# Rescheduling of the late modulation steps, their put-off PSUM evacuations and the weight splits around the output projection and the first MLP up-projection groups

A Trainium2 kernel in Tile, reviewed for correctness before it was run.

## The reference

~~~python
import jax, jax.numpy as jnp
from jax import lax
import numpy as np
D_MODEL = 2048
BATCH = 1
SEQ = 256
DEPTH = 1
CTX_LEN = 256
GRID_W = 64
HEAD_DIM = 64
N_Q_HEADS = D_MODEL // (2 * HEAD_DIM)
N_KV_HEADS = N_Q_HEADS // 4
ATTN_WIDTH = N_Q_HEADS * HEAD_DIM
KV_WIDTH = N_KV_HEADS * HEAD_DIM
POOL_WINDOWS = (2, 4, 8, 16)
POOL_GROUPS = len(POOL_WINDOWS)
POOL_WIDTH = D_MODEL - ATTN_WIDTH
POOL_GROUP_DIM = POOL_WIDTH // POOL_GROUPS
MIX_WIDTH = ATTN_WIDTH + POOL_WIDTH
IN_WIDTH = ATTN_WIDTH + 2 * KV_WIDTH + POOL_WIDTH
D_FF = 4 * D_MODEL
WINDOW = 128
BLOCK = 128
ROPE_BASE = 10000.0
N_MOD = 6
EPS = 1e-6
NEG_INF = -1e30
kernel_name = "hymba_style_window_gqa_pool_diffusion_block"
def rms_norm(x, w):
    xf = x.astype(jnp.float32)
    y = xf * lax.rsqrt(jnp.mean(xf * xf, axis=-1, keepdims=True) + EPS)
    return (y * w.astype(jnp.float32)).astype(x.dtype)
def ada_modulation(cond, w, b):
    m = jax.nn.silu(cond) @ w + b
    return jnp.split(m[..., None, :], N_MOD, axis=-1)
def modulate(h, shift, scale):
    return h * (1.0 + scale) + shift
def split_projection(p):
    B, L, _ = p.shape
    q, k, v, u = jnp.split(p, [ATTN_WIDTH, ATTN_WIDTH + KV_WIDTH, ATTN_WIDTH + 2 * KV_WIDTH], axis=-1)
    return (q.reshape(B, L, N_Q_HEADS, HEAD_DIM), k.reshape(B, L, N_KV_HEADS, HEAD_DIM),
            v.reshape(B, L, N_KV_HEADS, HEAD_DIM), u)
def axial_positions(seq_len):
    rows = seq_len // GRID_W
    row = jnp.broadcast_to(jnp.arange(rows)[:, None], (rows, GRID_W)).reshape(-1)
    col = jnp.broadcast_to(jnp.arange(GRID_W)[None, :], (rows, GRID_W)).reshape(-1)
    return row, col
def rope_2d(x, row, col):
    half = HEAD_DIM // 2
    inv_freq = ROPE_BASE ** (-jnp.arange(0, half, 2, dtype=jnp.float32) / half)
    def rot(xa, pos):
        ang = pos.astype(jnp.float32)[:, None] * inv_freq[None, :]
        cos = jnp.cos(ang)[None, :, None, :]
        sin = jnp.sin(ang)[None, :, None, :]
        x1, x2 = jnp.split(xa, 2, axis=-1)
        return jnp.concatenate([x1 * cos - x2 * sin, x1 * sin + x2 * cos], axis=-1)
    xf = x.astype(jnp.float32)
    out = jnp.concatenate([rot(xf[..., :half], row), rot(xf[..., half:], col)], axis=-1)
    return out.astype(x.dtype)
def latent_window_attention(q, k, v, k_ctx, v_ctx, sink):
    B, L, H, D = q.shape
    G = H // N_KV_HEADS
    nb = L // BLOCK
    scale = HEAD_DIM ** -0.5
    qb = q.reshape(B, nb, BLOCK, N_KV_HEADS, G, D)
    pad = ((0, 0), (BLOCK, BLOCK), (0, 0), (0, 0))
    kp = jnp.pad(k, pad).reshape(B, nb + 2, BLOCK, N_KV_HEADS, D)
    vp = jnp.pad(v, pad).reshape(B, nb + 2, BLOCK, N_KV_HEADS, D)
    kb = jnp.concatenate([kp[:, :-2], kp[:, 1:-1], kp[:, 2:]], axis=2)
    vb = jnp.concatenate([vp[:, :-2], vp[:, 1:-1], vp[:, 2:]], axis=2)
    s_win = jnp.einsum('bnqhgd,bnkhd->bhgnqk', qb, kb).astype(jnp.float32) * scale
    blk = jnp.arange(nb)[:, None, None] * BLOCK
    qpos = blk + jnp.arange(BLOCK)[None, :, None]
    kpos = blk - BLOCK + jnp.arange(3 * BLOCK)[None, None, :]
    valid = (jnp.abs(qpos - kpos) <= WINDOW) & (kpos >= 0) & (kpos < L)
    s_win = jnp.where(valid, s_win, NEG_INF)
    s_ctx = jnp.einsum('bnqhgd,bchd->bhgnqc', qb, k_ctx).astype(jnp.float32) * scale
    s_sink = jnp.broadcast_to(sink.astype(jnp.float32).reshape(N_KV_HEADS, G)[None, :, :, None, None, None],
                              s_win.shape[:-1] + (1,))
    p = jax.nn.softmax(jnp.concatenate([s_win, s_ctx, s_sink], axis=-1), axis=-1)
    n_win = 3 * BLOCK
    n_ctx = k_ctx.shape[1]
    p_win = p[..., :n_win].astype(v.dtype)
    p_ctx = p[..., n_win:n_win + n_ctx].astype(v.dtype)
    out = (jnp.einsum('bhgnqk,bnkhd->bnqhgd', p_win, vb)
           + jnp.einsum('bhgnqc,bchd->bnqhgd', p_ctx, v_ctx))
    return out.reshape(B, L, H * D)
def context_attention(q, k, v, sink):
    B, C, H, D = q.shape
    G = H // N_KV_HEADS
    qg = q.reshape(B, C, N_KV_HEADS, G, D)
    s = jnp.einsum('bqhgd,bkhd->bhgqk', qg, k).astype(jnp.float32) * (HEAD_DIM ** -0.5)
    s_sink = jnp.broadcast_to(sink.astype(jnp.float32).reshape(N_KV_HEADS, G)[None, :, :, None, None],
                              s.shape[:-1] + (1,))
    p = jax.nn.softmax(jnp.concatenate([s, s_sink], axis=-1), axis=-1)[..., :C].astype(v.dtype)
    out = jnp.einsum('bhgqk,bkhd->bqhgd', p, v)
    return out.reshape(B, C, H * D)
def multiscale_pool(u, pool_w, pool_scale):
    B, L, _ = u.shape
    uf = u.astype(jnp.float32)
    csum = jnp.pad(jnp.cumsum(uf, axis=1), ((0, 0), (1, 0), (0, 0)))
    t = jnp.arange(L)
    outs = []
    for g, w in enumerate(POOL_WINDOWS):
        lo = jnp.clip(t - w // 2, 0, L)
        hi = jnp.clip(t - w // 2 + w, 0, L)
        cs = csum[..., g * POOL_GROUP_DIM:(g + 1) * POOL_GROUP_DIM]
        mean = (cs[:, hi] - cs[:, lo]) / (hi - lo).astype(jnp.float32)[None, :, None]
        outs.append(mean - uf[..., g * POOL_GROUP_DIM:(g + 1) * POOL_GROUP_DIM])
    pooled = jnp.stack(outs, axis=2)
    mixed = jnp.einsum('blgc,gcd->blgd', pooled, pool_w.astype(jnp.float32)).reshape(B, L, POOL_WIDTH)
    return (mixed * pool_scale.astype(jnp.float32)).astype(u.dtype)
def squared_relu_mlp(h, w_up, w_down):
    return jnp.square(jax.nn.relu(h @ w_up)) @ w_down
def setup_inputs(seed: int = 0) -> dict:
    key = jax.random.key(seed)
    ks = jax.random.split(key, 18)
    f32 = jnp.float32
    nrm = lambda k, shape, s: jax.random.normal(k, shape, f32) * s
    return {
        "x": nrm(ks[0], (BATCH, SEQ, D_MODEL), 1.0),
        "c": nrm(ks[1], (BATCH, D_MODEL), 1.0),
        "ctx": nrm(ks[2], (BATCH, CTX_LEN, D_MODEL), 1.0),
        "c_ctx": nrm(ks[3], (D_MODEL,), 1.0),
        "norm_attn_w": 1.0 + nrm(ks[4], (DEPTH, D_MODEL), 0.02),
        "norm_mlp_w": 1.0 + nrm(ks[5], (DEPTH, D_MODEL), 0.02),
        "w_ada": nrm(ks[6], (DEPTH, D_MODEL, N_MOD * D_MODEL), 0.5 * D_MODEL ** -0.5),
        "b_ada": nrm(ks[7], (DEPTH, N_MOD * D_MODEL), 0.02),
        "w_in": nrm(ks[8], (DEPTH, D_MODEL, IN_WIDTH), D_MODEL ** -0.5),
        "attn_sink": nrm(ks[9], (DEPTH, N_Q_HEADS), 1.0),
        "pool_w": nrm(ks[10], (DEPTH, POOL_GROUPS, POOL_GROUP_DIM, POOL_GROUP_DIM), POOL_GROUP_DIM ** -0.5),
        "pool_scale": 1.0 + nrm(ks[11], (DEPTH, POOL_WIDTH), 0.1),
        "w_out": nrm(ks[12], (DEPTH, MIX_WIDTH, D_MODEL), MIX_WIDTH ** -0.5),
        "w_mlp_up": nrm(ks[13], (DEPTH, D_MODEL, D_FF), D_MODEL ** -0.5),
        "w_mlp_down": nrm(ks[14], (DEPTH, D_FF, D_MODEL), D_FF ** -0.5),
        "final_norm_w": 1.0 + nrm(ks[15], (D_MODEL,), 0.02),
    }
def reference(x, c, ctx, c_ctx, norm_attn_w, norm_mlp_w, w_ada, b_ada, w_in, attn_sink,
              pool_w, pool_scale, w_out, w_mlp_up, w_mlp_down, final_norm_w):
    seq_len = x.shape[1]
    row, col = axial_positions(seq_len)
    for layer in range(DEPTH):
        sh_a, sc_a, g_a, sh_m, sc_m, g_m = ada_modulation(c, w_ada[layer], b_ada[layer])
        csh_a, csc_a, cg_a, csh_m, csc_m, cg_m = ada_modulation(c_ctx, w_ada[layer], b_ada[layer])
        h = modulate(rms_norm(x, norm_attn_w[layer]), sh_a, sc_a)
        hc = modulate(rms_norm(ctx, norm_attn_w[layer]), csh_a, csc_a)
        q, k, v, u = split_projection(h @ w_in[layer])
        qc, kc, vc, uc = split_projection(hc @ w_in[layer])
        q = rope_2d(q, row, col)
        k = rope_2d(k, row, col)
        attn = latent_window_attention(q, k, v, kc, vc, attn_sink[layer])
        pool = multiscale_pool(u, pool_w[layer], pool_scale[layer])
        x = x + g_a * (jnp.concatenate([attn, pool], axis=-1) @ w_out[layer])
        hm = modulate(rms_norm(x, norm_mlp_w[layer]), sh_m, sc_m)
        x = x + g_m * squared_relu_mlp(hm, w_mlp_up[layer], w_mlp_down[layer])
        if layer < DEPTH - 1:
            attn_c = context_attention(qc, kc, vc, attn_sink[layer])
            pool_c = multiscale_pool(uc, pool_w[layer], pool_scale[layer])
            ctx = ctx + cg_a * (jnp.concatenate([attn_c, pool_c], axis=-1) @ w_out[layer])
            hcm = modulate(rms_norm(ctx, norm_mlp_w[layer]), csh_m, csc_m)
            ctx = ctx + cg_m * squared_relu_mlp(hcm, w_mlp_up[layer], w_mlp_down[layer])
    return rms_norm(x, final_norm_w)
_drawn_inputs = setup_inputs
def setup_inputs(seed=0):
    import zlib
    import numpy as np
    out = dict(_drawn_inputs(seed))
    spreads = {}
    factors = {'ctx': 3.62,
     'norm_attn_w': 8.0,
     'norm_mlp_w': 5.816,
     'attn_sink': 8.0,
     'pool_scale': 2.756,
     'final_norm_w': 2.762}
    for name, (base, spread) in spreads.items():
        noise = np.random.default_rng([zlib.crc32(name.encode()), seed]).standard_normal(out[name].shape)
        drawn = base * np.exp(spread * noise) if base else spread * noise
        out[name] = __import__('jax').numpy.asarray(drawn.astype(out[name].dtype))
    for name, factor in factors.items():
        out[name] = (out[name] * factor).astype(out[name].dtype)
    return out
~~~

## The kernel before

This version passed the check below.

Parts that the change does not touch are left out, as marked.

~~~python
from contextlib import ExitStack
import concourse.bass as bass
import concourse.tile as tile
from concourse import mybir
from concourse.masks import make_identity
from concourse._compat import with_exitstack
F32 = mybir.dt.float32
F32R = mybir.dt.float32r
I32 = mybir.dt.int32
AF = mybir.ActivationFunctionType
ALU = mybir.AluOpType
AX = mybir.AxisListType
P = 128
D = 2048
KC = 16
T = 256
NF = 8192
EPS = 1e-6
POOL_WINDOWS = (2, 4, 8, 16)
PAD = 8
MASKED = -1e30
N_RAW = 5
N_HALF = 6
N_AHEAD = 6
ADA_LATE = (
    ("m", 0, "pe"), ("m", 1, "pe"),
    ("g", 0, "pe"), ("g", 1, "pe"), ("g", 2, "pe"), ("g", 3, "pe"),
    ("m", 2, "dve"), ("m", 3, "dve"), ("m", 4, "dve"), ("m", 5, "pe"), ("m", 6, "dve"), ("m", 7, "dve"),
)
LATE_STEPS = [(i, kg) for i in range(12) for kg in range(4)]
LATE_STEPS[35:40] = LATE_STEPS[36:40] + LATE_STEPS[35:36]
LATE_IN = 4
LATE_ATTN = 20
LATE_OUT = (0, 1, 1, 1) * 3 + (0, 1, 1, 0)
LATE_NORM = 4
LATE_UP = (2,) + (1,) * 7 + (0,) * 4
OUT_ORDER = (0, 1, 2, 3)
IN_GROUPS = ((0, 2), (2, 2), (4, 4), (8, 4), (12, 4))
def gap(pool, n, name="gap"):
    pool.tile([P, n // 4], F32, tag=name, name=name, bufs=1)
class WeightStream:
    def __init__(self, nc, pool):
        self.nc, self.pool = nc, pool
        self.items, self.raw, self.split = [], {}, {}
        self.halves, self.n_load, self.n_half, self.n_used, self.pos = [], 0, 0, 0, 0
        self.hold, self.last = True, ()
    def add(self, kind, *loads, halves=2):
        if kind == "w":
            self.halves += [(len(self.items), h) for h in range(halves)]
        self.items.append((kind, loads, halves))
    def load_to(self, n):
        while self.n_load < min(n, len(self.items)):
            i = self.n_load
            t = self.pool.tile([P, 4, 512], F32, tag="raw", name="raw", bufs=N_RAW)
            for view, src in self.items[i][1]:
# ... lines 56 to 58 left out
    def split_to(self, n):
        nc = self.nc
        while self.n_half < min(n, len(self.halves)) and not self.hold:
            i, h = self.halves[self.n_half]
            if i >= self.n_load:
                break
            raw = self.raw[i][:, 2 * h : 2 * h + 2, :]
            hi = self.pool.tile([P, 2, 512], F32R, tag="hi", name="hi", bufs=N_HALF)
            lo = self.pool.tile([P, 2, 512], F32R, tag="lo", name="lo", bufs=N_HALF)
            up = nc.scalar.copy(hi, raw)
            low = nc.vector.tensor_tensor(lo, raw, hi.bitcast(F32), ALU.subtract)
            self.last = (up.ins, low.ins)
            self.split[i, h] = (hi, lo)
            self.n_half += 1
    def next(self, kind):
        i = self.pos
        assert self.items[i][0] == kind, (i, self.items[i][0], kind)
        self.pos += 1
        self.load_to(i + N_RAW)
        self.split_to(self.n_used + N_AHEAD)
        raw = self.raw.pop(i)
        if kind != "w":
            return raw
        n = self.items[i][2]
        self.n_used += n
        halves = [self.split.pop((i, h)) for h in range(n)]
        def parts(j, cols=slice(0, 512)):
            hi, lo = halves[j // 2]
            return hi[:, j % 2, cols], lo[:, j % 2, cols]
        return parts
@with_exitstack
def kernel_body(
# ... lines 91 to 95 left out
):
# ... lines 97 to 99 left out
    const = ctx.enter_context(tc.tile_pool(name="const", bufs=1, side="left"))
    wp = ctx.enter_context(tc.tile_pool(name="wp", bufs=1, side="left"))
    psum = ctx.enter_context(tc.tile_pool(name="psum", bufs=8, space=bass.MemoryType.PSUM))
    def bank(name="ps"):
        return psum.tile([P, 512], F32, tag="ps", name=name)
    S = WeightStream(nc, wp)
# ... lines 106 to 110 left out
    SH_A, SC_A, G_A, SH_M, SC_M, G_M = (i * D for i in range(6))
    def add_w(src):
        S.add("w", (lambda t: t, src))
    def add_ada(col, kg):
        S.add("ada", (lambda t: t, w_ada_v[:, 4 * kg : 4 * kg + 4, col : col + 512]))
    def group_ops(g, pairs):
        k0, n = IN_GROUPS[g]
        prod = [("kv", g, m) for m in range(4)]
        prod += [("qu", g, t, m) for t in range(4 * n // 4 if n == 4 else 2) for m in range(2 if n == 4 else 4)]
        if g == 0:
            prod = prod[4:8] + [("ctx",)] + prod[8:] + prod[:4]
        ada = [op for c in pairs for op in [("ada", c, kg) for kg in range(4)] + [("mod", c)]]
        ops, done = [], 0
        for i, op in enumerate(prod):
            ops.append(op)
            upto = min(len(ada), -(-len(ada) * (i + 1) // 11))
            ops += ada[done:upto]
            done = upto
        return ops
    in_ops = group_ops(0, [1]) + group_ops(1, [2, 3]) + group_ops(2, [4, 5]) + group_ops(3, [6, 7])
    last = group_ops(4, [])
    late = [(*ADA_LATE[i][:2], kg) for i, kg in LATE_STEPS]
    def add_ada_pair(c_, kg, scale, shift):
        ks = slice(4 * kg, 4 * kg + 4)
        S.add("ada", *((lambda t, o=o: t[:, :, o : o + 256], w_ada_v[:, ks, col + 256 * c_ : col + 256 * c_ + 256])
                       for o, col in ((0, scale), (256, shift))))
    def add_in(op):
        if op[0] == "ada":
            add_ada_pair(op[1], op[2], SC_A, SH_A)
        elif op[0] in ("kv", "qu") and op[-1] == 0:
            k0, n = IN_GROUPS[op[1]]
            if op[0] == "kv":
                S.add("w", (lambda t: t[:, 0:n, :], w_in_v[:, k0 : k0 + n, 1024:1536]), halves=n // 2)
            elif n == 4:
                col = (0, 512, 1536, 2048)[op[2]]
                add_w(w_in_v[:, k0 : k0 + 4, col : col + 512])
            else:
                col = (0, 1536)[op[2]]
                S.add("w", (lambda t: t.rearrange("p (k n) c -> p k (n c)", n=2), w_in_v[:, k0 : k0 + 2, col : col + 1024]))
        elif op[0] == "late":
            what, j, kg = late.pop(0)
            if what == "g":
                add_ada(G_A + 512 * j, kg)
            else:
                add_ada_pair(j, kg, SC_M, SH_M)
        elif op[0] == "pool":
            S.add("w", (lambda t: t.rearrange("p k (c d) -> p (k c) d", d=T), pool_w[0].rearrange("g (c p) d -> p (g c) d", p=P)))
    for kg in range(4):
        add_in(("ada", 0, kg))
    for op in in_ops:
        add_in(op)
    last_q, last_u = last[:8], last[8:]
    for i in range(LATE_IN):
        last_q.insert(3 + 2 * i, ("late",))
    attn_ops = []
    for i in range(4):
        attn_ops += last_u[2 * i : 2 * i + 2] + [("late",)] + [("mean", j) for j in ([0, 1] if i == 1 else [2, 3] if i == 3 else [])]
    n = 10
    attn_ops += [("mixb",)] + [("late",)] * (n - 4) + [("pool",)]
    for i in range(LATE_ATTN - n):
        if i < 4:
            attn_ops.append(("pools", i))
        attn_ops.append(("late",))
        if i < 4:
            attn_ops.append(("poolp", i))
    for op in last_q + attn_ops:
        add_in(op)
    for dg in range(4):
        for kg in OUT_ORDER:
            add_w(w_out_v[:, 4 * kg : 4 * kg + 4, 512 * dg : 512 * dg + 512])
            for _ in range(LATE_OUT[4 * dg + kg]):
                add_in(("late",))
    def add_up(f, kg):
        add_w(w_up_v[:, 4 * kg : 4 * kg + 4, 512 * f : 512 * f + 512])
    def add_down(b):
        for dg in range(4):
# ... lines 187 to 189 left out
            if b < 4:
                add_ada(G_M + 512 * b, dg)
    for _ in range(LATE_NORM):
        add_in(("late",))
    for i in range(12):
        add_up(i % 3, i // 3)
        for _ in range(LATE_UP[i]):
            add_in(("late",))
    assert not late
    add_down(0)
    for f in range(3, 16):
# ... lines 201 to 204 left out
    ident = const.tile([P, P], F32, name="ident")
    make_identity(nc, ident)
    ones = const.tile([P, P], F32, name="ones")
    nc.gpsimd.memset(ones, 1.0)
    selb = const.tile([P, P], F32, name="selb")
    sel = const.tile([P, 2], F32, name="sel")
    cols = const.tile([P, P], F32, name="cols")
    bcol = const.tile([P, P], F32, name="bcol")
    c_sil = const.tile([P, KC, 32], F32, name="c_sil")
    def rstd(pool, ss, n, rest=EPS):
        nv = pool.tile([P, n], F32, tag="rs_v", name="rs_v", bufs=2)
        y = pool.tile([P, n], F32, tag="rs_y", name="rs_y", bufs=2)
        u = pool.tile([P, n], F32, tag="rs_u", name="rs_u", bufs=2)
# ... lines 218 to 228 left out
        return y
    def mm3(ps, a, b, first, last):
        nc.tensor.matmul(ps, a[0], b[0], start=first, stop=False, skip_group_check=True)
        nc.tensor.matmul(ps, a[0], b[1], start=False, stop=False, skip_group_check=True)
        nc.tensor.matmul(ps, a[1], b[0], start=False, stop=last, skip_group_check=True)
    def ada_pe(finish):
        box = {}
        def step(kg):
# ... lines 237 to 245 left out
            if kg == 3:
                box["e"] = const.tile([P, 512], F32, tag="ada_e", name="ada_e", bufs=1)
                nc.scalar.copy(box["e"], ps)
        return [lambda kg=kg: step(kg) for kg in range(4)] + [lambda: finish(box["e"])]
    def ada_dve(finish):
        box = {}
        def step(kg):
            raw = S.next("ada")
            for j in range(4):
                sc = c_sil[:, 4 * kg + j, 0:1]
                if kg == 0 and j == 0:
                    box["e"] = mp.tile([P, 512], F32, tag="ada_v", name="ada_v", bufs=1)
# ... lines 258 to 260 left out
        return [lambda kg=kg: step(kg) for kg in range(4)] + [lambda: finish(box["e"])]
    def ada_cols(e, weights):
        ps = bank("ps_adac")
        for j in range(4):
            nc.tensor.matmul(ps[:, 2 * j : 2 * j + 2], e[:, 128 * j : 128 * j + 128], weights, start=True, stop=True)
        return ps[:, 0:8].rearrange("p (j s) -> p j s", s=2)
    def ada_scale(dst, ps, bc, wc):
        nc.vector.tensor_tensor(dst, ps, bc.unsqueeze(2).broadcast_to(list(ps.shape)), ALU.add)
        nc.vector.scalar_tensor_tensor(dst, dst, 1.0, wc.unsqueeze(2).broadcast_to(list(ps.shape)), ALU.add, ALU.mult)
    def ada_shift(dst, ps, bc):
        nc.vector.tensor_tensor(dst, ps, bc.unsqueeze(2).broadcast_to(list(ps.shape)), ALU.add)
    acc_es, hpa_es, hpb_es, st_es, xn_es = (ExitStack() for _ in range(5))
    accp = acc_es.enter_context(tc.tile_pool(name="accp", bufs=1, side="right", reuse_waits="tile"))
    hpa = hpa_es.enter_context(tc.tile_pool(name="hpa", bufs=1, side="right", reuse_waits="tile"))
    stp = st_es.enter_context(tc.tile_pool(name="stp", bufs=1, side="right", reuse_waits="tile"))
    xnp = xn_es.enter_context(tc.tile_pool(name="xnp", bufs=1, side="left", reuse_waits="tile"))
    vec = xnp.tile([P, P], F32, name="vec")
    brow = xnp.tile([P, P], F32, name="brow")
# ... lines 279 to 285 left out
    for i, src in enumerate((x[0:P], x[P:T], xc[0:P], xc[P:T])):
        t = xnp.tile([P, D], F32, name=f"xnat{i}")
# ... lines 288 to 302 left out
    am_a = const.tile([P, KC, 2], F32, name="am_a")
    sm_a = const.tile([P, KC, 2], F32, name="sm_a")
    def ada_attn(c_):
        k = slice(2 * c_, 2 * c_ + 2)
        def finish(e):
            ps = ada_cols(e, sel)
            ada_scale(am_a[:, k], ps[:, 0:2], bcol[:, 16 + 2 * c_ : 18 + 2 * c_], cols[:, 32 + 2 * c_ : 34 + 2 * c_])
            ada_shift(sm_a[:, k], ps[:, 2:4], bcol[:, k])
        return ada_pe(finish)
    xT = [stp.tile([P, 4, 512], F32, name=f"xT{g}") for g in range(4)]
    adas = {0: ada_attn(0)}
    def normalize(i):
        ss4 = stp.tile([P, 4], F32, tag="ss4", name="ss4", bufs=2)
        ss = stp.tile([P, 1], F32, tag="ss", name="ss", bufs=2)
        for q in range(4):
            junk = stp.tile([P, 512], F32, tag="junk", name="junk", bufs=2)
# ... lines 319 to 337 left out
    qa = [accp.tile([P, 2, T], F32, name=f"qa{i}") for i in range(4)]
    ua = [accp.tile([P, 2, T + 2 * PAD], F32, name=f"ua{i}") for i in range(4)]
    ka = [accp.tile([P, 512], F32, name=f"ka{i}") for i in range(2)]
    va = [accp.tile([P, 2, T], F32, name=f"va{i}") for i in range(2)]
    for t in ua:
        nc.gpsimd.memset(t, 0.0)
    def accumulate(dst, ps, first):
        if first:
            nc.scalar.copy(dst, ps)
        else:
            nc.vector.tensor_tensor(dst, ps, dst, ALU.add)
    hs, hparts = {}, {}
    def modulated(c_, streams=(0, 1)):
        pool = hpb if c_ in (2, 3, 6, 7) else hpa
        if 0 in streams:
            hhi = pool.tile([P, 2, 512], F32R, tag=f"hhi{c_ % 2}", name="hhi", bufs=1)
            hlo = pool.tile([P, 2, 512], F32R, tag=f"hlo{c_ % 2}", name="hlo", bufs=1)
            hparts[c_] = hhi, hlo
        hhi, hlo = hparts[c_]
        for j in range(2):
            k = 2 * c_ + j
            xk = xT[k // 4][:, k % 4, :]
            for s in streams:
                v = xk[:, T * s : T * s + T]
                nc.vector.tensor_scalar(v, v, am_a[:, k, s : s + 1], sm_a[:, k, s : s + 1], ALU.mult, ALU.add)
            ts_ = slice(T * streams[0], T * streams[-1] + T)
            up = nc.scalar.copy(hhi[:, j, ts_], xk[:, ts_])
            low = nc.vector.tensor_tensor(hlo[:, j, ts_], xk[:, ts_], hhi[:, j, ts_].bitcast(F32), ALU.subtract)
            hs[k] = lambda s, j=j: (hhi[:, j, s], hlo[:, j, s])
        return up.ins, low.ins
    in_w = {}
    def project_kv(g, m):
        k0, n = IN_GROUPS[g]
        if m == 0:
            in_w["w"] = S.next("w")
        w = in_w["w"]
        if m < 2:
            ps = bank("ps_k")
            for j in range(n):
                mm3(ps, w(j, slice(P * m, P * m + P)), hs[k0 + j](slice(0, 512)), j == 0, j == n - 1)
            accumulate(ka[m], ps, g == 0)
        else:
            ps = bank("ps_v").rearrange("p (i t) -> p i t", i=2)
            for i in range(2):
                t0 = P * (2 * (m - 2) + i)
                for j in range(n):
                    mm3(ps[:, i, :], hs[k0 + j](slice(t0, t0 + P)), w(j, slice(T, 512)), j == 0, j == n - 1)
            accumulate(va[m - 2], ps, g == 0)
    def project_qu(g, t, m):
        k0, n = IN_GROUPS[g]
        if m == 0:
            in_w["w"] = S.next("w")
        w = in_w["w"]
        if g == t == 0:
            pss = [bank("ps_qu").rearrange("p (i t) -> p i t", i=2) for _ in range(4 if m == 0 else 0)]
            for part, (a, h) in enumerate(((0, 0), (0, 1), (1, 0))):
                for j in range(n):
                    for m_, ps in enumerate(pss):
                        for i in range(2):
                            c0 = P * (2 * (m_ % 2) + i)
                            nc.tensor.matmul(
                                ps[:, i, :], w(2 * j + m_ // 2, slice(c0, c0 + P))[a], hs[k0 + j](slice(0, T))[h],
                                start=(part == i == j == 0), stop=(part == 2 and j == n - 1), skip_group_check=True,
                            )
            for m_, ps in enumerate(pss):
                accumulate(qa[m_], ps, True)
            return
        b, mm, nb = (m // 2, m % 2, 2) if n == 2 else (0, m, 1)
        ps = bank("ps_qu").rearrange("p (i t) -> p i t", i=2)
        for i in range(2):
            c0 = P * (2 * mm + i)
            for j in range(n):
                mm3(ps[:, i, :], w(nb * j + b, slice(c0, c0 + P)), hs[k0 + j](slice(0, T)), j == 0, j == n - 1)
        o = nb * t + b
        dst = qa[2 * o + mm] if o < 2 else ua[2 * (o - 2) + mm][:, :, PAD : PAD + T]
        accumulate(dst, ps, g == 0)
    am = const.tile([P, KC, 2], F32, name="am")
    sm = const.tile([P, KC, 2], F32, name="sm")
    gate = {}
    def late_part(what, j, engine):
        ada, weights, spread = (ada_pe, sel, selb) if engine == "pe" else (ada_dve, ones[:, 0:2], ones)
        def finish(e):
            if what == "m":
                k = slice(2 * j, 2 * j + 2)
                ps = ada_cols(e, weights)
                ada_scale(am[:, k], ps[:, 0:2], bcol[:, 64 + 2 * j : 66 + 2 * j], cols[:, 48 + 2 * j : 50 + 2 * j])
                ada_shift(sm[:, k], ps[:, 2:4], bcol[:, 48 + 2 * j : 50 + 2 * j])
            else:
                ps = bank("ps_g")
                nc.tensor.matmul(ps, spread, e, start=True, stop=True)
                gs = gate["a"][:, 512 * j : 512 * j + 512]
                nc.vector.tensor_tensor(gs, ps, gs, ALU.add)
        return ada(finish)
    late_parts = [late_part(*part) for part in ADA_LATE]
    late_iter = iter(LATE_STEPS)
    late_finish = []
    def run_late(n):
        for _ in range(n):
            i, kg = next(late_iter, (None, None))
            while late_finish:
                late_finish.pop(0)()
            if i is not None:
                late_parts[i][kg]()
                if kg == 3:
                    late_finish.append(late_parts[i][4])
    def run_in(op):
        if op[0] == "ada":
            c_, kg = op[1:]
            if kg == 0:
                adas[c_] = ada_attn(c_)
            adas[c_][kg]()
        elif op[0] == "mod":
            adas[op[1]][4]()
            modulated(op[1])
# ... lines 452 to 459 left out
        elif op[0] == "pool":
            in_w["pool"] = S.next("w")
        elif op[0] == "poolp":
            pool_project(op[1])
        elif op[0] == "pools":
            pool_split(op[1])
        else:
            run_late(1)
    mixa = hpb = None
    cast, sub = modulated(0, (0,))
    S.hold = False
    with tc.issue_after(sub):
        S.split_to(1)
        with tc.issue_after(cast):
            S.split_to(2)
    first_split = S.last
    for op in in_ops:
        if op[0] == "ctx":
            with tc.issue_after(first_split[0]), tc.issue_after(first_split[1]):
                normalize(2)
                normalize(3)
            modulated(0, (1,))
            xn_es.close()
            mixa = ctx.enter_context(tc.tile_pool(name="mixa", bufs=1, side="left", reuse_waits="tile"))
            hpb = hpb_es.enter_context(tc.tile_pool(name="hpb", bufs=1, side="left", reuse_waits="tile"))
            gap(hpb, 192)
        else:
            run_in(op)
    gap(hpa, 128)
# ... lines 489 to 491 left out
    atp = at_es.enter_context(tc.tile_pool(name="atp", bufs=1, side="right", reuse_waits="tile"))
    mixb = None
    def parts(j):
        pool = mixa if j < 8 else mixb
        both = pool.tile([P, 2, T], F32R, tag=f"mx{j}", name=f"mx{j}", bufs=1)
        return both[:, 0, :], both[:, 1, :], both.rearrange("p a t -> p (a t)")
    rope = atp.tile([P, 2, T], F32, name="rope")
    nc.gpsimd.dma_start(out=rope, in_=rope_tab)
    edge = atp.tile([P, 4, 2, PAD], F32, name="edge")
    nc.gpsimd.dma_start(out=edge, in_=edge_tab.rearrange("a b e -> (a b e)").partition_broadcast(P).rearrange("p (a b e) -> p a b e", a=4, b=2))
    sink = atp.tile([P, 16], F32, name="sink")
    nc.gpsimd.dma_start(out=sink, in_=attn_sink[0].partition_broadcast(P))
    nsink = atp.tile([P, 16], F32, name="nsink")
    nc.vector.tensor_scalar(nsink, sink, -1.0, None, ALU.mult)
    mask = atp.tile([P, 2, P], F32, name="mask")
    nc.gpsimd.memset(mask, 0.0)
# ... lines 508 to 511 left out
    mask_r = atp.tile([P, 2, P], F32R, name="mask_r")
    ident_r = atp.tile([P, P], F32R, name="ident_r")
# ... lines 514 to 516 left out
    def rotate(t):
        n = t.shape[1]
        tmp = atp.tile([P, 2, T + 2 * PAD], F32, tag="win", name="rot", bufs=3)[:, 0:n, 0:T]
# ... lines 520 to 524 left out
    def split_keys(g):
        hi = atp.tile([P, 512], F32R, tag="khi", name="khi", bufs=2)
        lo = atp.tile([P, 512], F32R, tag="klo", name="klo", bufs=2)
# ... lines 528 to 534 left out
    def split_queries(cc):
        for i in range(2):
            t = atp.tile([P, T], F32R, tag=f"qs{i}", name=f"qs{i}", bufs=2)
# ... lines 538 to 542 left out
    def pool_mean(g):
# ... lines 544 to 546 left out
        while s < w:
            b = atp.tile([P, 2, T + 2 * PAD], F32, tag="win", name="win", bufs=3)
# ... lines 549 to 558 left out
    def pool_split(g):
        m = ua[g][:, :, PAD : PAD + T]
        hi = atp.tile([P, 2, T], F32R, tag="plhi", name="plhi", bufs=1)
        lo = atp.tile([P, 2, T], F32R, tag="pllo", name="pllo", bufs=1)
# ... lines 563 to 579 left out
    class Unit:
# ... lines 581 to 594 left out
        def maxima(self):
            st = atp.tile([P, 4, 2], F32, tag="st", name="st", bufs=6)
# ... lines 597 to 601 left out
        def exponentials(self):
            self.p = atp.tile([P, 2, 512], F32, tag="p", name="p", bufs=3)
# ... lines 604 to 613 left out
        def transpose(self):
            if self.qb == 0:
                pTs[self.cc] = atp.tile([P, 4, 2, T], F32, tag="pT", name="pT", bufs=1)
# ... lines 617 to 635 left out
    def open_mixb():
        nonlocal mixb
        hpb_es.close()
        mixb = ctx.enter_context(tc.tile_pool(name="mixb", bufs=1, side="left", reuse_waits="tile"))
        gate["a"] = mixb.tile([P, D], F32, tag="gate", name="ga", bufs=1)
        nc.gpsimd.dma_start(out=gate["a"], in_=b_ada[0, G_A : G_A + D].partition_broadcast(P))
    for op in last_q:
        run_in(op)
# ... lines 644 to 650 left out
    def fill_to(share):
        nonlocal done
        while done < min(len(attn_ops), round(len(attn_ops) * share)):
            run_in(attn_ops[done])
            done += 1
    split_queries(0)
    for n in range(len(units) + 3):
# ... lines 658 to 661 left out
        fill_to((n + 0.5) / 17)
        if n >= 4 and n % 2 == 0:
            attend((n - 4) // 2)
        if 2 <= n < 18:
# ... lines 666 to 670 left out
        if n < 16:
            units[n].exponentials()
            if n % 2 == 0 and n < 14:
                split_queries(n // 2 + 1)
        fill_to((n + 1) / 17)
    at_es.close()
    acc_es.close()
    xp = ctx.enter_context(tc.tile_pool(name="xp", bufs=1, side="right", reuse_waits="tile"))
    x2 = xp.tile([P, 2, D], F32, name="x2")
    nc.gpsimd.dma_start(out=x2, in_=x.rearrange("(i p) d -> p i d", p=P))
    mp = ctx.enter_context(tc.tile_pool(name="mp", bufs=1, side="right", reuse_waits="tile"))
    wo_es = ExitStack()
    wop = wo_es.enter_context(tc.tile_pool(name="wop", bufs=1, side="right", reuse_waits="tile"))
    x2T = [wop.tile([P, 4, T], F32, name=f"x2T{g}") for g in range(4)]
    ss2 = wop.tile([P, 2, 4], F32, name="ss2")
    def transpose_group(dg):
        for i in range(2):
            tp = bank("tp_x")
            for j in range(4):
                k = 4 * dg + j
                nc.tensor.transpose(tp[:, P * j : P * j + P], x2[:, i, P * k : P * k + P], ident)
            nc.scalar.copy(x2T[dg][:, :, P * i : P * i + P], tp.rearrange("p (j t) -> p j t", j=4))
    def out_group(dg, then=None):
        pss = [bank("ps_w0"), bank("ps_w1")]
        for n, kg in enumerate(OUT_ORDER):
            w = S.next("w")
            for i in range(2):
                for j in range(4):
                    mhi, mlo = mix[4 * kg + j]
                    s = slice(P * i, P * i + P)
                    mm3(pss[i], (mhi[:, s], mlo[:, s]), w(j), n == 0 and j == 0, n == 3 and j == 3)
            run_late(LATE_OUT[4 * dg + kg])
            if dg and n == 1:
                transpose_group(dg - 1)
        ds_ = slice(512 * dg, 512 * dg + 512)
        if then:
            then()
        for i in range(2):
            t = wop.tile([P, 512], F32, tag="t", name="t", bufs=3)
            xs = x2[:, i, ds_]
            nc.vector.tensor_tensor(t, pss[i], gate["a"][:, ds_], ALU.mult)
            nc.vector.tensor_tensor(xs, xs, t, ALU.add)
            nc.scalar.activation(t, xs, AF.Square, accum_out=ss2[:, i, dg : dg + 1])
    for dg in range(3):
        out_group(dg)
    out_group(3, lambda: run_late(LATE_NORM))
    transpose_group(3)
    ssum = wop.tile([P, 2], F32, name="ssum")
    nc.vector.tensor_reduce(ssum, ss2, axis=AX.X, op=ALU.add)
    r = rstd(wop, ssum, 2)
    diag = wop.tile([P, 2, P], F32, name="diag")
    for i in range(2):
        nc.vector.tensor_scalar(diag[:, i, :], ident, r[:, i : i + 1], None, ALU.mult)
    ps_r = bank("ps_r")
    nc.tensor.matmul(ps_r[:, 0:T], ones, diag.rearrange("p i t -> p (i t)"), start=True, stop=True)
    rb = wop.tile([P, T], F32, name="rb")
    rb_ready = nc.vector.tensor_copy(rb, ps_r[:, 0:T])
    gate_m = mixb.tile([P, D], F32, tag="gate", name="gm", bufs=1)
    nc.gpsimd.dma_start(out=gate_m, in_=b_ada[0, G_M : G_M + D].partition_broadcast(P))
    hm = []
    def modulate_m(kg):
        new = [parts(4 * kg + j) for j in range(4)]
        hm.extend(new)
        for part in range(2):
            for j in range(4):
                k, v, (hi, lo, _) = 4 * kg + j, x2T[kg][:, j, :], new[j]
                if part == 0:
                    nc.vector.scalar_tensor_tensor(v, v, am[:, k, 0:1], rb, ALU.mult, ALU.mult)
                    nc.scalar.activation(hi, v, AF.Identity, bias=sm[:, k, 0:1])
                else:
                    low = nc.vector.scalar_tensor_tensor(lo, v, sm[:, k, 0:1], hi.bitcast(F32), ALU.add, ALU.subtract)
        return low.ins
    def activation(pss):
        ahi = mp.tile([P, 4, T], F32R, tag="ahi", name="ahi", bufs=3)
        alo = mp.tile([P, 4, T], F32R, tag="alo", name="alo", bufs=3)
        gap(mp, 64)
        for m in range(4):
            t = mp.tile([P, T], F32, tag="act", name="act", bufs=2)
            if pss[m].shape[1] == T:
                nc.scalar.activation(t, pss[m], AF.Relu)
                nc.vector.tensor_tensor(t, t, t, ALU.mult)
            else:
                nc.scalar.copy(t, pss[m][:, T : 2 * T])
                nc.vector.tensor_tensor(t, pss[m][:, 0:T], t, ALU.add)
                nc.vector.scalar_tensor_tensor(t, t, 0.0, t, ALU.max, ALU.mult)
            nc.scalar.copy(ahi[:, m, :], t)
            nc.vector.tensor_tensor(alo[:, m, :], t, ahi[:, m, :].bitcast(F32), ALU.subtract)
        return ahi, alo
    def up_group():
        pss = [bank("ps_up") for _ in range(4)]
        for kg in range(4):
            w = S.next("w")
            for part in range(2):
                for m in range(4):
                    for j in range(4):
                        k = 4 * kg + j
                        wk = w(j, slice(P * m, P * m + P))[part]
                        ps, h = (pss[m][:, 0:T], hm[k][0]) if part else (pss[m], hm[k][2])
                        nc.tensor.matmul(ps, wk, h, start=part == k == 0, stop=part == 1 and k == KC - 1, skip_group_check=True)
        return activation(pss)
    def first_up_groups():
        banks = [bank("ps_up") for _ in range(6)]
        sums = [[banks[2 * f + m // 2][:, T * (m % 2) : T * (m % 2) + T] for m in range(4)] for f in range(3)]
        acts = []
        def products(f, w, ks, ms=range(4)):
            for m in ms:
                for k in ks:
                    mm3(sums[f][m], w(k % 4, slice(P * m, P * m + P)), hm[k], k == 0 and m % 2 == 0, k == KC - 1)
        behind = modulate_m(0)
        for kg in range(3):
            for f in range(3):
                w = S.next("w")
                if kg == f == 0:
                    for a, h in ((0, 0), (1, 0), (0, 1)):
                        for k in range(4):
                            for m in range(4):
                                nc.tensor.matmul(sums[f][m], w(k, slice(P * m, P * m + P))[a], hm[k][h],
                                                 start=a == h == k == 0 and m % 2 == 0, stop=False, skip_group_check=True)
                else:
                    products(f, w, range(4 * kg, 4 * kg + 4))
                with tc.issue_after(behind):
                    run_late(LATE_UP[3 * kg + f])
                    if kg == 2 and f == 1:
                        run_late(1)
                if f == 1:
                    with tc.issue_after(behind):
                        modulate_m(kg + 1)
        used = S.n_used + N_HALF
        ws = [S.next("w")]
        S.hold = True
        ws += [S.next("w") for _ in range(2)]
        S.hold = False
        for k, free in ((12, (1, 1, 1)), (14, (3, 5, 6))):
            for f in range(3):
                products(f, ws[f], (k, k + 1))
                S.split_to(used + free[f])
                if k == 14:
                    acts.append(activation(sums[f]))
        return acts
    def down_group(b, dg, acts):
        pss = [bank("ps_d0"), bank("ps_d1")]
        for h in range(2):
            w, (ahi, alo) = S.next("w"), acts[h]
            for i in range(2):
                for j in range(4):
                    s = slice(P * i, P * i + P)
                    mm3(pss[i], (ahi[:, j, s], alo[:, j, s]), w(j), h == 0 and j == 0, h == 1 and j == 3)
        return pss
    def gate_m_chunk(j, e):
        ps = bank("ps_gm")
        nc.tensor.matmul(ps, ones, e, start=True, stop=True)
        gs = gate_m[:, 512 * j : 512 * j + 512]
        nc.vector.tensor_tensor(gs, ps, gs, ALU.add)
    early = first_up_groups()
    wo_es.close()
    yp = ctx.enter_context(tc.tile_pool(name="yp", bufs=1, side="right", reuse_waits="tile"))
    y = [yp.tile([P, 2, 512], F32, name=f"y{dg}") for dg in range(4)]
    ss3 = yp.tile([P, 2, 5], F32, name="ss3")
    for b in range(7):
        acts = early[0:2] if b == 0 else [early[2], up_group()] if b == 1 else [up_group(), up_group()]
        steps = ada_dve(lambda e, b=b: gate_m_chunk(b, e)) if b < 4 else None
        for dg in range(4):
            pss = down_group(b, dg, acts)
            for i in range(2):
                accumulate(y[dg][:, i, :], pss[i], b == 0)
            if steps:
                steps[dg]()
                if dg == 3:
                    steps[4]()
    acts = [up_group()]
    for dg in range(4):
        ds_ = slice(512 * dg, 512 * dg + 512)
        yg = y[dg]
        nc.vector.tensor_tensor(yg, yg, gate_m[:, ds_].unsqueeze(1).broadcast_to([P, 2, 512]), ALU.mult)
        nc.vector.tensor_tensor(yg, yg, x2[:, :, ds_], ALU.add)
    acts.append(up_group())
    fw = wp.tile([P, D], F32, tag="raw", name="fw", bufs=N_RAW)
    nc.gpsimd.dma_start(out=fw, in_=final_w.partition_broadcast(P))
    mean = yp.tile([P, 2], F32, name="mean")
    def last_sums(dg, i, c, ps):
        n = ps.shape[1]
        t = mp.tile([P, 512], F32, tag="t", name="t", bufs=2)[:, 0:n]
        s, yi = slice(512 * dg + c, 512 * dg + c + n), y[dg][:, i, c : c + n]
        nc.vector.tensor_tensor(t, ps, gate_m[:, s], ALU.mult)
        nc.vector.tensor_tensor(t, t, yi, ALU.add)
        a = ss3[:, i, 3 + c // T : 4 + c // T] if dg == 3 else ss3[:, i, dg : dg + 1]
        if dg < 3 or i == 0:
            nc.scalar.activation(yi, t, AF.Square, accum_out=a)
        else:
            nc.vector.scalar_tensor_tensor(yi, t, 1.0, t, ALU.mult, ALU.mult, accum_out=a)
        if dg < 3:
            nc.vector.tensor_tensor(x2[:, i, s], t, fw[:, s], ALU.mult)
        return t
    def finish(i, ts, last):
        n = 3 + len(ts)
        nc.vector.tensor_reduce(mean[:, i : i + 1], ss3[:, i, 0:n], axis=AX.X, op=ALU.add)
        nc.vector.tensor_scalar(mean[:, i : i + 1], mean[:, i : i + 1], 1.0 / D, EPS, ALU.mult, ALU.add)
        ts.append(last())
        r = rstd(yp, ss3[:, i, n : n + 1], 1, mean[:, i : i + 1])
        w = D - 1536
        for h, t in enumerate(ts):
            s = slice(1536 + w // len(ts) * h, 1536 + w // len(ts) * (h + 1))
            nc.vector.scalar_tensor_tensor(x2[:, i, s], t, r, fw[:, s], ALU.mult, ALU.mult)
        for q, eng in ((3, nc.sync), (0, nc.sync), (1, nc.scalar), (2, nc.sync)):
            xs = x2[:, i, 512 * q : 512 * q + 512]
            if q < 2 or q == 2 and i == 0:
                nc.scalar.activation(xs, xs, AF.Copy, scale=r)
            elif q == 2:
# ... lines 879 to 895 left out
_INS = ['x', 'c', 'ctx', 'c_ctx', 'norm_attn_w', 'norm_mlp_w', 'w_ada', 'b_ada', 'w_in', 'attn_sink',
        'pool_w', 'pool_scale', 'w_out', 'w_mlp_up', 'w_mlp_down', 'final_norm_w']
_OUTS = [((1, 256, 2048), 'float32')]
# ... lines 899 to 913 left out
def kernel(**inputs):
# ... lines 915 to 923 left out
    for name, value in feeds.items():
        a = _np.ascontiguousarray(value)
        arrays[f"in_{name}_dram"] = a
        args.append(nc.dram_tensor(f"in_{name}_dram", a.shape, _mybir.dt.from_np(a.dtype), kind="ExternalInput").ap())
    for i, (shape, dtype) in enumerate(_OUTS):
        dt = _mybir.dt.from_np(_np.dtype(dtype))
        args.append(nc.dram_tensor(f"out_{i}_dram", shape, dt, kind="ExternalOutput").ap())
# ... lines 931 to 936 left out
~~~

## The change

The change shortens the stretch between the output projection and the first up-projection matmuls. The late adaLN steps run in plain order from a generator. One more step runs in the first output group, and eight run across the up-projection loop. The column evacuations of two chunks are put off until after the first up products. Splitting of the first up weight is held back and then released one half at a time at chosen points, behind the residual add and inside `modulate_m(0)`. `S.low` lets the next modulation queue behind the second up weight's split.

~~~diff
--- before.py
+++ after.py
@@ -26,15 +26,13 @@
     ("m", 0, "pe"), ("m", 1, "pe"),
     ("g", 0, "pe"), ("g", 1, "pe"), ("g", 2, "pe"), ("g", 3, "pe"),
     ("m", 2, "dve"), ("m", 3, "dve"), ("m", 4, "dve"), ("m", 5, "pe"), ("m", 6, "dve"), ("m", 7, "dve"),
 )
-LATE_STEPS = [(i, kg) for i in range(12) for kg in range(4)]
-LATE_STEPS[35:40] = LATE_STEPS[36:40] + LATE_STEPS[35:36]
 LATE_IN = 4
 LATE_ATTN = 20
-LATE_OUT = (0, 1, 1, 1) * 3 + (0, 1, 1, 0)
+LATE_OUT = (1, 1, 1, 1) + (0, 1, 1, 1) * 2 + (0, 1, 1, 0)
 LATE_NORM = 4
-LATE_UP = (2,) + (1,) * 7 + (0,) * 4
+LATE_UP = (0,) + (1,) * 8 + (0,) * 3
 OUT_ORDER = (0, 1, 2, 3)
 IN_GROUPS = ((0, 2), (2, 2), (4, 4), (8, 4), (12, 4))
 def gap(pool, n, name="gap"):
     pool.tile([P, n // 4], F32, tag=name, name=name, bufs=1)
@@ -42,9 +40,9 @@
     def __init__(self, nc, pool):
         self.nc, self.pool = nc, pool
         self.items, self.raw, self.split = [], {}, {}
         self.halves, self.n_load, self.n_half, self.n_used, self.pos = [], 0, 0, 0, 0
-        self.hold, self.last = True, ()
+        self.hold, self.last, self.low = True, (), {}
     def add(self, kind, *loads, halves=2):
         if kind == "w":
             self.halves += [(len(self.items), h) for h in range(halves)]
         self.items.append((kind, loads, halves))
@@ -67,8 +65,9 @@
             lo = self.pool.tile([P, 2, 512], F32R, tag="lo", name="lo", bufs=N_HALF)
             up = nc.scalar.copy(hi, raw)
             low = nc.vector.tensor_tensor(lo, raw, hi.bitcast(F32), ALU.subtract)
             self.last = (up.ins, low.ins)
+            self.low[i, h] = low.ins
             self.split[i, h] = (hi, lo)
             self.n_half += 1
     def next(self, kind):
         i = self.pos
@@ -128,9 +127,9 @@
             done = upto
         return ops
     in_ops = group_ops(0, [1]) + group_ops(1, [2, 3]) + group_ops(2, [4, 5]) + group_ops(3, [6, 7])
     last = group_ops(4, [])
-    late = [(*ADA_LATE[i][:2], kg) for i, kg in LATE_STEPS]
+    late = [(what, j, kg) for what, j, _ in ADA_LATE for kg in range(4)]
     def add_ada_pair(c_, kg, scale, shift):
         ks = slice(4 * kg, 4 * kg + 4)
         S.add("ada", *((lambda t, o=o: t[:, :, o : o + 256], w_ada_v[:, ks, col + 256 * c_ : col + 256 * c_ + 256])
                        for o, col in ((0, scale), (256, shift))))
@@ -413,34 +412,44 @@
         accumulate(dst, ps, g == 0)
     am = const.tile([P, KC, 2], F32, name="am")
     sm = const.tile([P, KC, 2], F32, name="sm")
     gate = {}
-    def late_part(what, j, engine):
-        ada, weights, spread = (ada_pe, sel, selb) if engine == "pe" else (ada_dve, ones[:, 0:2], ones)
-        def finish(e):
-            if what == "m":
-                k = slice(2 * j, 2 * j + 2)
-                ps = ada_cols(e, weights)
-                ada_scale(am[:, k], ps[:, 0:2], bcol[:, 64 + 2 * j : 66 + 2 * j], cols[:, 48 + 2 * j : 50 + 2 * j])
-                ada_shift(sm[:, k], ps[:, 2:4], bcol[:, 48 + 2 * j : 50 + 2 * j])
-            else:
-                ps = bank("ps_g")
-                nc.tensor.matmul(ps, spread, e, start=True, stop=True)
-                gs = gate["a"][:, 512 * j : 512 * j + 512]
-                nc.vector.tensor_tensor(gs, ps, gs, ALU.add)
-        return ada(finish)
-    late_parts = [late_part(*part) for part in ADA_LATE]
-    late_iter = iter(LATE_STEPS)
-    late_finish = []
+    def late_steps():
+        for what, j, engine in ADA_LATE:
+            ada, weights, spread = (ada_pe, sel, selb) if engine == "pe" else (ada_dve, ones[:, 0:2], ones)
+            def finish(e, what=what, j=j, weights=weights, spread=spread):
+                if what == "m":
+                    k = slice(2 * j, 2 * j + 2)
+                    ps = ada_cols(e, weights)
+                    def rest():
+                        ada_scale(am[:, k], ps[:, 0:2], bcol[:, 64 + 2 * j : 66 + 2 * j], cols[:, 48 + 2 * j : 50 + 2 * j])
+                        ada_shift(sm[:, k], ps[:, 2:4], bcol[:, 48 + 2 * j : 50 + 2 * j])
+                    if put_off is None:
+                        rest()
+                    else:
+                        put_off.append(rest)
+                else:
+                    ps = bank("ps_g")
+                    nc.tensor.matmul(ps, spread, e, start=True, stop=True)
+                    gs = gate["a"][:, 512 * j : 512 * j + 512]
+                    nc.vector.tensor_tensor(gs, ps, gs, ALU.add)
+            steps = ada(finish)
+            yield from steps[:3]
+            def last(steps=steps):
+                steps[3]()
+                late_finish.append(steps[4])
+            yield last
+    late_finish, put_off = [], None
+    late_iter = late_steps()
+    def finish_late():
+        while late_finish:
+            late_finish.pop(0)()
     def run_late(n):
         for _ in range(n):
-            i, kg = next(late_iter, (None, None))
-            while late_finish:
-                late_finish.pop(0)()
-            if i is not None:
-                late_parts[i][kg]()
-                if kg == 3:
-                    late_finish.append(late_parts[i][4])
+            f = next(late_iter, None)
+            finish_late()
+            if f:
+                f()
     def run_in(op):
         if op[0] == "ada":
             c_, kg = op[1:]
             if kg == 0:
@@ -708,14 +717,29 @@
         for i in range(2):
             t = wop.tile([P, 512], F32, tag="t", name="t", bufs=3)
             xs = x2[:, i, ds_]
             nc.vector.tensor_tensor(t, pss[i], gate["a"][:, ds_], ALU.mult)
-            nc.vector.tensor_tensor(xs, xs, t, ALU.add)
+            add = nc.vector.tensor_tensor(xs, xs, t, ALU.add)
             nc.scalar.activation(t, xs, AF.Square, accum_out=ss2[:, i, dg : dg + 1])
+        return add.ins
     for dg in range(3):
         out_group(dg)
-    out_group(3, lambda: run_late(LATE_NORM))
+    def behind_output():
+        nonlocal put_off
+        before = late_finish[:]
+        late_finish.clear()
+        S.hold, put_off = True, []
+        run_late(LATE_NORM)
+        for f in before:
+            f()
+    added = out_group(3, behind_output)
+    S.hold = False
+    with tc.issue_after(added):
+        S.split_to(S.n_half + 1)
+    S.hold = True
     transpose_group(3)
+    finish_late()
+    late_rest, put_off = put_off, None
     ssum = wop.tile([P, 2], F32, name="ssum")
     nc.vector.tensor_reduce(ssum, ss2, axis=AX.X, op=ALU.add)
     r = rstd(wop, ssum, 2)
     diag = wop.tile([P, 2, P], F32, name="diag")
@@ -727,19 +751,22 @@
     rb_ready = nc.vector.tensor_copy(rb, ps_r[:, 0:T])
     gate_m = mixb.tile([P, D], F32, tag="gate", name="gm", bufs=1)
     nc.gpsimd.dma_start(out=gate_m, in_=b_ada[0, G_M : G_M + D].partition_broadcast(P))
     hm = []
-    def modulate_m(kg):
+    def modulate_m(kg, between=None):
         new = [parts(4 * kg + j) for j in range(4)]
         hm.extend(new)
         for part in range(2):
             for j in range(4):
                 k, v, (hi, lo, _) = 4 * kg + j, x2T[kg][:, j, :], new[j]
                 if part == 0:
-                    nc.vector.scalar_tensor_tensor(v, v, am[:, k, 0:1], rb, ALU.mult, ALU.mult)
+                    low = nc.vector.scalar_tensor_tensor(v, v, am[:, k, 0:1], rb, ALU.mult, ALU.mult)
                     nc.scalar.activation(hi, v, AF.Identity, bias=sm[:, k, 0:1])
                 else:
                     low = nc.vector.scalar_tensor_tensor(lo, v, sm[:, k, 0:1], hi.bitcast(F32), ALU.add, ALU.subtract)
+            if between and part == 0:
+                with tc.issue_after(low.ins):
+                    between()
         return low.ins
     def activation(pss):
         ahi = mp.tile([P, 4, T], F32R, tag="ahi", name="ahi", bufs=3)
         alo = mp.tile([P, 4, T], F32R, tag="alo", name="alo", bufs=3)
@@ -775,9 +802,12 @@
         def products(f, w, ks, ms=range(4)):
             for m in ms:
                 for k in ks:
                     mm3(sums[f][m], w(k % 4, slice(P * m, P * m + P)), hm[k], k == 0 and m % 2 == 0, k == KC - 1)
-        behind = modulate_m(0)
+        def second_half():
+            S.hold = False
+            S.split_to(S.n_half + 1)
+        behind = modulate_m(0, second_half)
         for kg in range(3):
             for f in range(3):
                 w = S.next("w")
                 if kg == f == 0:
@@ -788,16 +818,20 @@
                                                  start=a == h == k == 0 and m % 2 == 0, stop=False, skip_group_check=True)
                 else:
                     products(f, w, range(4 * kg, 4 * kg + 4))
                 with tc.issue_after(behind):
+                    if kg == f == 0:
+                        for rest in late_rest:
+                            rest()
                     run_late(LATE_UP[3 * kg + f])
-                    if kg == 2 and f == 1:
-                        run_late(1)
                 if f == 1:
+                    if kg == 0:
+                        behind = max((i, S.low[i, h]) for i, h in S.low if (i, h) == (S.pos - 2, 1))[1]
                     with tc.issue_after(behind):
                         modulate_m(kg + 1)
         used = S.n_used + N_HALF
         ws = [S.next("w")]
+        finish_late()
         S.hold = True
         ws += [S.next("w") for _ in range(2)]
         S.hold = False
         for k, free in ((12, (1, 1, 1)), (14, (3, 5, 6))):
~~~

## The check

The check is the build for the chip, then a run in the instruction-level simulator with its race detector on. The run must end, and the outputs must be finite and agree with the reference within bounds. The ways it can end:

A. it passes
B. a data race: two accesses to the same memory (SBUF, PSUM or DRAM) that nothing orders, a PSUM bank conflict among them
C. a semaphore race: a wait that different increments can meet, or an increment or clear that is not ordered with a wait and can change what the wait sees
D. deadlock or hang: instructions wait on each other for ever, whether the build finds the cycle, the simulator stops, or the run times out
E. NaN or inf turns up in an output or on the way
F. wrong values: finite, but they differ from the reference by more than the check allows
G. a read of memory that was never written or still holds another tile's data, or an access out of bounds
H. the build refuses the kernel: no space, an operand or instruction that the hardware rules do not allow, or a check of the builder such as low-precision accumulation
I. the chip stops the program with an error

## The review, before the run

**Stream order and counts.** Late steps run: 4 (`LATE_IN`) + 20 (`LATE_ATTN`) + 12 (`LATE_OUT`) + 4 (`LATE_NORM`) + 8 (`LATE_UP`) = 48, so `assert not late` holds. The consumer takes "w" and "ada" items in the order in which they were added. Safe.

**Hold and splits.** Call the item positions W15 = p+4, L36–39 = p+5..p+8, U0 = p+9, U1 = p+10, L40 = p+11.
- At W15 only items up to p+8 are loaded, so U0 cannot be split yet.
- The four held "ada" steps load up to p+12.
- `S.split_to(S.n_half + 1)` then splits U0's first half. `second_half` clears the hold and splits the other half before `S.next("w")` pops U0.
- The next six halves fit `N_HALF = 6`, because the slots they reuse belong to W13–W15, whose matmuls are already emitted.
- The later hold around U10 and U11 finds all six halves already split.
- No KeyError and no slot cycle. Safe.

**`S.low` lookup.** At kg=0, f=1, after one late step, `S.pos` is p+12. So `S.pos - 2` is U1, and exactly one entry matches. Safe.

**PSUM.** The put-off m4 and m5 each hold one bank from `ada_cols` until `rest()`. The six `ps_up` banks make eight with them. The transpose banks, `ps_r` and the output banks all have readers that depend on nothing later. The rests wait only for `modulate_m(0)`, which needs m0 and m1. The later `ada_cols` of m6 and m7 reuse the freed banks. No deadlock found.

**`ada_v`, `ada_e`.** `ada_v` has one buffer. m4's reader is emitted in `behind_output` before m6 first writes the tag. m5 is on the "pe" path and uses `ada_e`. Safe.

**`am`/`sm` producers against `modulate_m`.** This is the least trustworthy place. Chunk j writes k = 2j, 2j+1. `modulate_m(kg)` reads k = 4kg..4kg+3 through `am[:, k, 0:1]` and `sm[:, k, 0:1]`.
- `modulate_m(0)` needs m0 and m1, finished long before. Safe.
- `modulate_m(1)` needs m2 and m3 (steps 24–31). m3's finish runs with step 32 in output group 2, when `put_off` is None. Safe.
- `modulate_m(2)` is called at kg=1, f=1. It needs m4 and m5, whose rests run at kg=f=0. Safe.
- `modulate_m(3)` is called at kg=2, f=1, which is loop index 7. It needs m6 and m7.

Steps 40–47 are m6 and m7. With `LATE_UP = (0,) + (1,) * 8 + (0,) * 3`, step 40 runs at index 1 and step 46 at index 7. Step 47, the last quarter of m7, runs only at index 8.

m6's finish runs with step 44 at index 5, which is in time. m7's finish is appended by step 47 and called only by the `finish_late()` after `ws = [S.next("w")]`. Both come after the `modulate_m(kg + 1)` of index 7.

The old table put step 47 at index 7, and the removed `if kg == 2 and f == 1: run_late(1)` forced its finish before `modulate_m(3)`.

So `nc.vector.scalar_tensor_tensor(v, v, am[:, k, 0:1], rb, ...)` for k = 14, 15 reads columns of `am` that nothing has written. The `Identity` activation does the same with `sm`. Both are single-buffer `const` tiles with no other writer of those columns.

Dependency tracking follows program order. It makes m7's later writes wait for these reads (WAR) and cannot move the writes ahead, so this is no race. If that read went through, the simulator's NaN fill would enter `x2T`, then `hm[14]` and `hm[15]`, then every up-projection sum. The first faulty event is the read of unwritten `am` columns. A tool that reports only the resulting NaN would show it as E.

**Numerics.** The split products are otherwise unchanged.

Chances: A 3%, B 1%, C 1%, D 3%, E 34%, F 2%, G 54%, H 2%, I 0%.

Forecast: G.

## The result

The version read memory that it had not written, or went out of bounds.

~~~text
RuntimeError: Attempt to read data for sbuf tensor am_287 (id: 64) accessed memory that's uninitialized
~~~

## The repair

A later version passed the same check. Against the failing version:

~~~diff
--- before.py
+++ after.py
@@ -746,33 +746,33 @@
     for i in range(2):
         nc.vector.tensor_scalar(diag[:, i, :], ident, r[:, i : i + 1], None, ALU.mult)
     ps_r = bank("ps_r")
     nc.tensor.matmul(ps_r[:, 0:T], ones, diag.rearrange("p i t -> p (i t)"), start=True, stop=True)
     rb = wop.tile([P, T], F32, name="rb")
     rb_ready = nc.vector.tensor_copy(rb, ps_r[:, 0:T])
     gate_m = mixb.tile([P, D], F32, tag="gate", name="gm", bufs=1)
     nc.gpsimd.dma_start(out=gate_m, in_=b_ada[0, G_M : G_M + D].partition_broadcast(P))
     hm = []
-    def modulate_m(kg, between=None):
-        new = [parts(4 * kg + j) for j in range(4)]
+    def modulate_m(ks, between=None):
+        new = [parts(k) for k in ks]
         hm.extend(new)
         for part in range(2):
-            for j in range(4):
-                k, v, (hi, lo, _) = 4 * kg + j, x2T[kg][:, j, :], new[j]
+            for k, (hi, lo, _) in zip(ks, new):
+                v = x2T[k // 4][:, k % 4, :]
                 if part == 0:
                     low = nc.vector.scalar_tensor_tensor(v, v, am[:, k, 0:1], rb, ALU.mult, ALU.mult)
-                    nc.scalar.activation(hi, v, AF.Identity, bias=sm[:, k, 0:1])
+                    up = nc.scalar.activation(hi, v, AF.Identity, bias=sm[:, k, 0:1])
                 else:
                     low = nc.vector.scalar_tensor_tensor(lo, v, sm[:, k, 0:1], hi.bitcast(F32), ALU.add, ALU.subtract)
             if between and part == 0:
                 with tc.issue_after(low.ins):
                     between()
-        return low.ins
+        return low.ins, up.ins
     def activation(pss):
         ahi = mp.tile([P, 4, T], F32R, tag="ahi", name="ahi", bufs=3)
         alo = mp.tile([P, 4, T], F32R, tag="alo", name="alo", bufs=3)
         gap(mp, 64)
         for m in range(4):
             t = mp.tile([P, T], F32, tag="act", name="act", bufs=2)
             if pss[m].shape[1] == T:
                 nc.scalar.activation(t, pss[m], AF.Relu)
                 nc.vector.tensor_tensor(t, t, t, ALU.mult)
@@ -800,43 +800,46 @@
         sums = [[banks[2 * f + m // 2][:, T * (m % 2) : T * (m % 2) + T] for m in range(4)] for f in range(3)]
         acts = []
         def products(f, w, ks, ms=range(4)):
             for m in ms:
                 for k in ks:
                     mm3(sums[f][m], w(k % 4, slice(P * m, P * m + P)), hm[k], k == 0 and m % 2 == 0, k == KC - 1)
         def second_half():
             S.hold = False
             S.split_to(S.n_half + 1)
-        behind = modulate_m(0, second_half)
-        for kg in range(3):
+        behind, up = modulate_m(range(4), second_half)
+        with tc.issue_after(behind), tc.issue_after(up):
+            w = S.next("w")
+            for a, h in ((0, 0), (1, 0), (0, 1)):
+                for k in range(4):
+                    for m in range(4):
+                        nc.tensor.matmul(sums[0][m], w(k, slice(P * m, P * m + P))[a], hm[k][h],
+                                         start=a == h == k == 0 and m % 2 == 0, stop=False, skip_group_check=True)
+            w = S.next("w")
+            behind = S.low[S.pos - 1, 1]
+            with tc.issue_after(behind):
+                for rest in late_rest:
+                    rest()
+                products(1, w, range(4))
+                run_late(LATE_UP[1])
+                modulate_m(range(4, 8))
+            products(2, S.next("w"), range(4))
+            run_late(LATE_UP[2])
+        for kg in (1, 2):
             for f in range(3):
-                w = S.next("w")
-                if kg == f == 0:
-                    for a, h in ((0, 0), (1, 0), (0, 1)):
-                        for k in range(4):
-                            for m in range(4):
-                                nc.tensor.matmul(sums[f][m], w(k, slice(P * m, P * m + P))[a], hm[k][h],
-                                                 start=a == h == k == 0 and m % 2 == 0, stop=False, skip_group_check=True)
-                else:
-                    products(f, w, range(4 * kg, 4 * kg + 4))
-                with tc.issue_after(behind):
-                    if kg == f == 0:
-                        for rest in late_rest:
-                            rest()
-                    run_late(LATE_UP[3 * kg + f])
+                products(f, S.next("w"), range(4 * kg, 4 * kg + 4))
+                run_late(LATE_UP[3 * kg + f])
                 if f == 1:
-                    if kg == 0:
-                        behind = max((i, S.low[i, h]) for i, h in S.low if (i, h) == (S.pos - 2, 1))[1]
-                    with tc.issue_after(behind):
-                        modulate_m(kg + 1)
+                    modulate_m((8, 9, 10, 11) if kg == 1 else (12, 13))
         used = S.n_used + N_HALF
         ws = [S.next("w")]
         finish_late()
+        modulate_m((14, 15))
         S.hold = True
         ws += [S.next("w") for _ in range(2)]
         S.hold = False
         for k, free in ((12, (1, 1, 1)), (14, (3, 5, 6))):
             for f in range(3):
                 products(f, ws[f], (k, k + 1))
                 S.split_to(used + free[f])
                 if k == 14:
                     acts.append(activation(sums[f]))
~~~

## Which parts matter

Each of these was run through the same check:

- the repair without its part at lines 834 to 834 (from `S.hold = True`) of the failing version: was refused by the build ("IndexError: list index out of range /   line 968, in kernel: kernel_body(tc, *args) /   line 860, in kernel_body: early = first_up_groups()")

## Why

**Fault.** The cause is the new `LATE_UP = (0,) + (1,) * 8 + (0,) * 3` together with the removed `if kg == 2 and f == 1: run_late(1)`. They move the end of the last late chunk behind its reader.

**Count.** Each entry of `ADA_LATE` takes four steps, so chunk m7, the twelfth, is steps 44 to 47. The steps run before the up loop number 4 (`LATE_IN`) + 20 (`LATE_ATTN`) + 12 (`LATE_OUT`) + 4 (`LATE_NORM`) = 40. The up loop therefore begins at step 40.

With `i = 3 * kg + f`, `LATE_UP[0]` is 0 and indices 1 to 8 run one step each. Index 1 runs step 40, index 7 runs step 46 and index 8 runs step 47.

A chunk's `am` and `sm` columns are written by its finish. Step 47 only appends that finish to `late_finish`. In the up loop it is next called by the `finish_late()` after `ws = [S.next("w")]`.

At index 7 (kg=2, f=1) `modulate_m(kg + 1)` is `modulate_m(3)`, which reads k = 12 to 15. Chunk m6 (k = 12, 13) was finished at index 5 by step 44. Chunk m7 (k = 14, 15) was not.

So `nc.vector.scalar_tensor_tensor(v, v, am[:, k, 0:1], rb, ALU.mult, ALU.mult)` reads columns of `am` whose only writer, `ada_scale`, comes later in the code. A read traced before the write gets no dependency on it. The write must instead wait for the read.

The matching `sm` columns are unwritten too. The `Identity` activation that reads them needs the `v` that the Vector instruction writes, so for each k the `am` read comes first. That agrees with the tool naming `am_287`.

**Before the change.** The old tables ran 39 steps before the up loop. Index 0 ran two and indices 1 to 7 one each, so the 48th step fell at index 7. The extra `run_late(1)` then found the iterator empty and ran only m7's finish, before `modulate_m(3)`.

**Repair.** Three parts remove the fault.
- `modulate_m(ks, ...)` takes a list of k in place of a group of four.
- At index 7 only `(12, 13)` is modulated, for which m6 is complete.
- `modulate_m((14, 15))` follows `finish_late()`, which writes m7's columns. It precedes the products of k = 14, 15.

This is a cure: the writer now comes before the reader, and no memory is filled merely to quiet the check.

The part run at line 834 is the insertion of `modulate_m((14, 15))` before `S.hold = True`. Without it `hm` ends at 14 entries and the products index past it, which agrees with "IndexError: list index out of range". The rest of the repair thus needs that line. The run does not test the other parts.

By reading, these change scheduling only: the returned `up.ins`, the unrolled kg=0 trips, the nested `issue_after` blocks, `behind = S.low[S.pos - 1, 1]` (the same U1 entry as the old `max(...)`), and the dropped `issue_after` at kg = 1 and 2. Leaving them out was not run.

**Not settled.** The message names no instruction and no columns. That they are k = 14 and 15 rests on the count above.

## On a chip

Yes, by the code: `modulate_m(3)` would use whatever bytes lay in `am` and `sm` for k = 14 and 15, and every up-projection sum of the kernel contracts over those two chunks, so the output would very likely be wrong. Nothing shown says what unwritten SBUF holds on a chip, and no chip run is shown.

## The review in hindsight

The forecast was right, both in letter and in cause. The deciding step was to give each late step a number and set it against the loop index of its consumer: "Step 47, the last quarter of m7, runs only at index 8", while `modulate_m(3)` is called at index 7.

The second decisive point was to separate the step from its finish. The review saw that step 47 only appends the finish, and that the `finish_late()` which calls it comes after the read. Comparing with the removed `run_late(1)` then explained why the old table was safe.

It also named `am` as the first unwritten tile to be read, which the message confirms. The 34% left on E allowed for a report of the resulting NaN. The tool reported the read itself. No real flaw shows in the reasoning.

## What to carry to other kernels

When steps that produce columns of a shared tile are moved along a schedule table, number every step and set the trip of its final write against the trip of its first reader. A total that matches, as `assert not late` checks, says nothing about that order. Where a producer's write is deferred to a later flush, count from the flush and not from the step. Before deleting a lone extra call such as `if kg == 2 and f == 1: run_late(1)`, find out which flush it forced.
